# A change to a kernel

A Trainium2 kernel in Tile for eight cores. Each change is traced through the code before it is run; then its result is given, and at the end why.

## The inputs

From the reference program:

~~~python
D_MODEL = 1024
BATCH = 1
SEQ = 2048
DEPTH = 1
SSM_WIDTH = 512
SSM_GROUP = 16
SSM_GROUPS = SSM_WIDTH // SSM_GROUP
SSM_STATE = 64
ATT_HEADS = 8
ATT_HEAD_DIM = 64
ATT_WIDTH = ATT_HEADS * ATT_HEAD_DIM
KV_LATENT = 128
IDX_HEADS = 4
IDX_HEAD_DIM = 64
TOPK_MAX = 256
Q_BLOCK = 128
FFN_HIDDEN = ((-(-8 * D_MODEL // 3) + 255) // 256) * 256
IN_SIZES = (SSM_WIDTH, ATT_WIDTH, KV_LATENT, IDX_HEADS * IDX_HEAD_DIM, IDX_HEAD_DIM, IDX_HEADS, D_MODEL, D_MODEL)
D_IN = sum(IN_SIZES)
EPS = 1e-6
kernel_name = "hybrid_s5_dsa_swiglu_adaln"
~~~

The reference program's inputs, by name, type and shape, before any split over the cores:

~~~text
x: bfloat16 [1, 2048, 1024]
c: bfloat16 [1, 1024]
w_mod: bfloat16 [1, 1024, 6144]
b_mod: bfloat16 [1, 6144]
norm1_g: bfloat16 [1, 1024]
w_in: bfloat16 [1, 1024, 3524]
ssm_a_re: bfloat16 [1, 32, 64]
ssm_a_im: bfloat16 [1, 32, 64]
ssm_log_dt: bfloat16 [1, 32]
ssm_b_re: bfloat16 [1, 32, 64, 16]
ssm_b_im: bfloat16 [1, 32, 64, 16]
ssm_c_re: bfloat16 [1, 32, 16, 64]
ssm_c_im: bfloat16 [1, 32, 16, 64]
ssm_d: bfloat16 [1, 512]
w_ssm_glu: bfloat16 [1, 512, 2048]
b_ssm_glu: bfloat16 [1, 2048]
kv_norm_g: bfloat16 [1, 128]
idx_k_norm_g: bfloat16 [1, 64]
w_uk: bfloat16 [1, 128, 8, 64]
w_uv: bfloat16 [1, 128, 8, 64]
w_attn_proj: bfloat16 [1, 512, 1024]
w_out: bfloat16 [1, 1024, 1024]
norm2_g: bfloat16 [1, 1024]
w_ffn_gate: bfloat16 [1, 1024, 2816]
w_ffn_up: bfloat16 [1, 1024, 2816]
w_ffn_down: bfloat16 [1, 2816, 1024]
final_g: bfloat16 [1024]
~~~

## The kernel

This version passes the check below. Parts that the changes do not touch are left out, as marked.

~~~python
import math
import numpy as np
import concourse.bass as bass
from concourse import mybir
from concourse.replica_groups import PhysicalAddress, get_dma_mask_from_physical, logical_to_physical_core_id
F32 = mybir.dt.float32
BF16 = mybir.dt.bfloat16
F16 = mybir.dt.float16
ACT = mybir.ActivationFunctionType
OP = mybir.AluOpType
AX = mybir.AxisListType
CORES = ("core_a", "core_b", "hbm")
# ... lines 13 to 16 left out
TWO_PI = 2.0 * math.pi
D, HID, TOPK = 1024, 2816, 256
C_XS, C_Q, C_IX, C_GA = 0, 512, 1024, 1476
# ... lines 20 to 37 left out
def kernel(tc, ins, outs):
    nc = tc.nc
    out = outs[0]
    vec, act, pool, pe, sp = nc.vector, nc.scalar, nc.gpsimd, nc.tensor, nc.sync
    import contextlib
    st = contextlib.ExitStack()
    with st:
        cst = st.enter_context(tc.sbuf_pool(name="cst", bufs=1))
        sml = st.enter_context(tc.sbuf_pool(name="sml", bufs=2))
        wk = st.enter_context(tc.sbuf_pool(name="wk", bufs=2))
        big = st.enter_context(tc.sbuf_pool(name="big", bufs=1))
        ring = st.enter_context(tc.sbuf_pool(name="ring", bufs=1))
        phase = contextlib.ExitStack()
        st.enter_context(phase)
        def newpool(name):
            phase.close()
            return phase.enter_context(tc.sbuf_pool(name=name, bufs=1, reuse_waits="tile"))
        er = newpool("er")
        ps = st.enter_context(tc.psum_pool(name="ps", bufs=4))
        pl = st.enter_context(tc.psum_pool(name="pl", bufs=2))
        def T(shape, dt, name, p=cst, **kw):
            return p.tile(list(shape), dt, name=name, **kw)
        def mmps(name="mm"):
            return ps.tile([128, 512], F32, name=name, tag="mm")
        def allgather(dst, src, stream=None):
            with tc.collective(replica_groups=GROUPS, shared_outs=[dst], sems=1, stream=stream) as cc:
                (r,) = cc.sems
                n = len(src.shape) - 1
                f = " ".join("abcd"[:n])
                inc = cc.remote_dma_broadcast_einops(dst, src, remote_sem=r, repeat=f"R p {f} -> S p R {f}")
                cc.wait_inc(r, inc, acquire=[dst])
# ... lines 69 to 73 left out
                cc.wait_inc(r, inc, acquire=[dst])
        ET = mybir.EngineType
        start = contextlib.ExitStack()
        start.enter_context(tc.manual_schedule(engines={ET.PE, ET.Activation, ET.DVE, ET.Pool, ET.SP}))
        crw = T([8, 128], BF16, "crw")
        sp.dma_start(crw[:], ins["c"][0].rearrange("(k p) -> k p", p=128))
        pid = sp.partition_id()
        lvals = nc.inline_tensor(np.repeat(np.arange(8, dtype=np.float32)[:, None], 128, 1).reshape(8, 128, 1))
        lval = T([128, 1], F32, "lval")
        sp.dma_start(lval[:], lvals[bass.ds(pid, 1)].rearrange("o p f -> (o p) f"))
        wmod = T([128, 8, 768], BF16, "wmod", er, tag="w0")
        wmv = ins["w_mod"][0].rearrange("(k p) n -> p k n", p=128)
        sp.dma_start(wmod[:, 0:4], wmv[:, 0:4])
        act.dma_start(wmod[:, 4:8], wmv[:, 4:8])
        x_sb = T([128, 2, D], BF16, "x_sb", big)
        xv = ins["x"][0].rearrange("(t j l) d -> l j t d", l=8, j=128)
        sp.dma_start(x_sb[:], xv[bass.ds(pid, 1)].rearrange("o j t d -> (o j) t d"))
        def wview(name, c0=None, c1=None):
            v = ins[name][0]
            if c0 is not None:
                v = v[:, c0:c1]
            return v.rearrange("(k p) n -> p k n", p=128)
        wix = T([128, 8, N_IX], BF16, "wix", er)
        idf = T([128, 128], F32, "idf")
        pool.memset(idf[:], 0.0)
        pool.affine_select(out=idf[:], in_=idf[:], compare_op=OP.not_equal, fill=1.0, base=0,
                           pattern=[[-1, 128]], channel_multiplier=1)
        mhalf = T([128, 8], F32, "mhalf")
        pool.memset(mhalf[:], -0.5)
        ddB = T([128, 8, 256], F32, "ddB", er)
        pool.iota(ddB[:], pattern=[[1, 8], [8, 256]], base=-1024, channel_multiplier=-8,
                  allow_small_or_imprecise_dtypes=True)
        rows = T([46, 128], BF16, "rows")
        pool.dma_start(rows[24:30, :], ins["b_mod"][0].rearrange("(k p) -> k p", p=128))
        pool.dma_start(rows[8:16, :], ins["norm1_g"][0].rearrange("(k p) -> k p", p=128))
        pool.dma_start(rows[16:24, :], ins["norm2_g"][0].rearrange("(k p) -> k p", p=128))
        pool.dma_start(rows[30:46, :], ins["b_ssm_glu"][0].rearrange("(k p) -> k p", p=128))
        pool.dma_start(rows[0:8, :], ins["final_g"].rearrange("(k p) -> k p", p=128))
        def bcast(ap_1d, n, name):
            t = T([128, n], BF16, name)
            pool.dma_start(t[:], ap_1d.unsqueeze(0).broadcast_to([128, n]))
            return t
        gc = bcast(ins["kv_norm_g"][0], 128, "gc")
        gk = bcast(ins["idx_k_norm_g"][0], 64, "gk")
        def pt_(name, shape=(128, 4), p=cst):
            return T(list(shape), F32, name, p)
        def ptt(o, a, b, op):
            pool.tensor_tensor(out=o, in0=a, in1=b, op=op)
        def pts(o, a, s1, s2, o1, o2=None):
            if o2 is None:
# ... lines 124 to 139 stand in the diff
            v = ins[name][0].rearrange("(g s) " + pat + " -> s g " + pat, s=8)
            return v[bass.ds(pid, 1)].rearrange("o g " + pat + " -> (o g) " + pat)
        rws = T([12, 128], BF16, "rws")
        crow = T([64, 2, 2, 64], BF16, "crow")
        br = T([128, 4, 16], BF16, "br")
        bi = T([128, 4, 16], BF16, "bi")
        ldt = T([128, 4], BF16, "ldt")
        ldv = ins["ssm_log_dt"][0].rearrange("(g s) -> s g", s=8)[bass.ds(pid, 1)]
        sp.dma_start(ldt[:], ldv.broadcast_to([128, 4]))
        dre = mine("ssm_a_re", "p").unsqueeze(1).broadcast_to([4, 2, 64])
        dim_ = mine("ssm_a_im", "p").unsqueeze(1).broadcast_to([4, 2, 64])
        sp.dma_start(rws[0:4, :].rearrange("g (h p) -> g h p", h=2), dre)
        sp.dma_start(rws[4:8, :].rearrange("g (h p) -> g h p", h=2), dim_)
        dv = ins["ssm_d"][0].rearrange("(g s c) -> s g c", s=8, c=16)[bass.ds(pid, 1)].rearrange("o g c -> (o g) c")
        sp.dma_start(rws[8:12, :].rearrange("g (l c) -> g l c", l=8), dv.unsqueeze(1).broadcast_to([4, 8, 16]))
        for h in range(2):
            for bt, nm in ((br, "ssm_b_re"), (bi, "ssm_b_im")):
                sp.dma_start(bt[64 * h:64 * h + 64], mine(nm, "p c").rearrange("g p c -> p g c"))
        for i, nm in enumerate(("ssm_c_re", "ssm_c_im")):
            for g in range(4):
                sp.dma_start(crow[16 * g:16 * g + 16, i, 0, :], mine(nm, "c p")[g])
        idb = T([128, 128], BF16, "idb")
        vec.tensor_copy(idb[:], idf[:])
        ones_f = T([128, 128], F32, "ones_f")
        vec.memset(ones_f[:], 1.0)
        idh = T([128, 128], F16, "idh")
        vec.tensor_copy(idh[:], idf[:])
        ones_h = T([128, 128], F16, "ones_h")
        vec.memset(ones_h[:], 1.0)
        def rsqrt_pool(dst, src, w):
            pool.tensor_tensor(out=dst, in0=src, in1=mhalf[:, 0:w], op=OP.pow)
        tp = ps.tile([128, 512], BF16, name="tp", tag="mm")
        pe.transpose(tp[:, 0:8], crw[:, :], idb[0:8, 0:8])
        condf = T([128, 8], F32, "condf")
        act.activation(condf[:], tp[:, 0:8], ACT.Silu)
        cond2 = T([128, 8, 2], BF16, "cond2")
        vec.tensor_copy(cond2[:, :, 0], condf[:])
        vec.tensor_tensor(out=cond2[:, :, 1], in0=condf[:], in1=cond2[:, :, 0], op=OP.subtract)
        accA = T([128, 8, 128], F32, "accA", big)
        accB = T([128, 8, 256], F32, "accB", big, tag="accB")
        lvA = T([128, 1], F32, "lvA")
        vec.tensor_scalar(lvA[:], lval[:], -1024.0, None, op0=OP.add)
        ddd = T([128, 8, 128], F32, "ddd", er)
        dd2 = T([128, 8, 256], F32, "dd2", er)
        act.activation(dd2[:], ddB[:], ACT.Copy, scale=-DELTA * ACC)
        for acc, n, lv in ((accA, 128, lvA), (accB, 256, lval)):
            vec.tensor_scalar(acc[:], ddB[:, :, 0:n], lv[:, 0:1], NEG_S * ACC, op0=OP.is_gt, op1=OP.mult)
            if n == 128:
                vec.tensor_scalar(ddd[:], ddB[:, :, 0:n], 1024.0, -DELTA * ACC, op0=OP.add, op1=OP.mult)
                vec.tensor_tensor(out=acc[:], in0=acc[:], in1=ddd[:], op=OP.add)
        pms = []
        for kh in range(2):
            pm = pl.tile([128, 1024], F32, name="pm", tag="pb")
# ... lines 193 to 197 left out
        tp2 = ps.tile([128, 512], BF16, name="tp2", tag="mm")
# ... lines 199 to 205 left out
        vec.tensor_tensor(out=m6[:, 1], in0=m6[:, 0], in1=pms[1], op=OP.add)
        vec.tensor_tensor(out=mod6[:], in0=m6[:, 1, :, 0], in1=pvec[:, 24:30], op=OP.add)
        vec.tensor_tensor(out=mod6[:], in0=mod6[:], in1=m6[:, 1, :, 1], op=OP.add)
        mod = T([128, 8, 6], F32, "mod")
        allgather(mod[:], mod6[:])
# ... lines 211 to 215 left out
        edges = (-7.5 * DELTA, 2048.5 * DELTA)
        nedge = T([128, 2], F32, "nedge")
        cut4, edge4 = T([128, 4], F32, "cut4"), T([128, 4], F32, "edge4")
        for e in range(2):
            vec.memset(edge4[:, 2 * e:2 * e + 2], edges[e])
            for t in range(2):
                vec.memset(cut4[:, 2 * e + t:2 * e + t + 1], cuts[t])
        for e in range(2):
            vec.memset(nedge[:, e:e + 1], -edges[e])
        ssv = T([128, 2], F32, "ssv")
        sq = [T([128, D], BF16, f"sq{t}", er) for t in range(2)]
        rs1 = T([128, 2], F32, "rs1")
        xn = T([128, 2, D], F32, "xn", er)
        for t in range(2):
            act.activation(sq[t][:], x_sb[:, t, :], ACT.Square, accum_out=ssv[:, t:t + 1])
            vec.tensor_scalar(ssv[:, t:t + 1], ssv[:, t:t + 1], 1.0 / D, EPS, op0=OP.mult, op1=OP.add)
            rsqrt_pool(rs1[:, t:t + 1], ssv[:, t:t + 1], 1)
            vec.tensor_scalar(xn[:, t, :], x_sb[:, t, :], rs1[:, t:t + 1], None, op0=OP.mult)
        dtv = T([128, 4], F32, "dtv")
        act.activation(dtv[:], ldt[:], ACT.Exp)
        def wtile(name, shape, view, after=None, eng=vec):
            t = T(shape, BF16, name, ring, tag="w", bufs=RING)
            if after is not None:
                eng.tensor_copy(t[:, 0, 0:1], after)
            sp.dma_start(t[:], view)
            return t
        modf = mod[:].rearrange("p r i -> p (r i)")
        shift1, scale1, gate1 = modf[:, 0:8], modf[:, 8:16], modf[:, 16:24]
        shift2, scale2, gate2 = modf[:, 24:32], modf[:, 32:40], modf[:, 40:48]
        a1 = T([128, 8], F32, "a1")
        vec.scalar_tensor_tensor(out=a1[:], in0=scale1, scalar=1.0, in1=pvec[:, 8:16], op0=OP.add, op1=OP.mult)
        m24 = T([128, 24], BF16, "m24")
        for i, g_ in enumerate((gate1, gate2, fg)):
            vec.tensor_copy(m24[:, 8 * i:8 * i + 8], g_)
        a2 = T([128, 8], F32, "a2")
        vec.scalar_tensor_tensor(out=a2[:], in0=scale2, scalar=1.0, in1=pvec[:, 16:24], op0=OP.add, op1=OP.mult)
        gkm = T([128, 1], F32, "gkm")
        vec.tensor_reduce(out=gkm[:], in_=gk[:], axis=AX.X, op=OP.max, apply_absolute_value=True)
        uh = T([128, 8, 256], BF16, "uh", big)
        ul = T([128, 8, 256], BF16, "ul", er)
        pts_ = [pl.tile([128, 1024], F32, name="pix", tag="pb") for _ in range(2)]
        trs = {}
        def xtrans(t):
            for k in range(8):
                if t == 0 and k % 2 == 0:
                    tx = mmps("tx")
                    trs[k], trs[k + 1] = tx[:, 0:256], tx[:, 256:512]
                pe.transpose(trs[k][:, 128 * t:128 * t + 128], xn[:, t, 128 * k:128 * k + 128], idf[:])
        def proj(k):
            for t in range(2):
# ... lines 266 to 271 stand in the diff
        pe.matmul(svt, lhsT=rws[:, :], rhs=idb[0:12, 0:12], start=True, stop=True)
        xtrans(1)
        act.copy(svec[:], svt)
        trg = pt_("trg", (128, 4, 4, NP))
        are, aim = svec[:, 0:4], svec[:, 4:8]
        ar = pt_("ar", p=er)
        ptt(ar[:], are, dtv[:], OP.mult)
        tau = pt_("tau", p=er)
        ptt(tau[:], aim, dtv[:], OP.mult)
        pts(tau[:], tau[:], 1.0 / TWO_PI, None, OP.mult)
        rnd = pt_("rnd", p=er)
        pts(rnd[:], tau[:], MAGIC, MAGIC, OP.add, OP.subtract)
        ptt(tau[:], tau[:], rnd[:], OP.subtract)
        t8 = pt_("t8")
        pts(t8[:], tau[:], 8.0, None, OP.mult)
        pts(rnd[:], t8[:], MAGIC, MAGIC, OP.add, OP.subtract)
        ptt(t8[:], t8[:], rnd[:], OP.subtract)
        ang = pt_("ang", (128, 4, 4, NP), p=er)
        mg = pt_("mg", (128, 2, 4, NP))
        def outer(o, v, w):
            ptt(o, v.unsqueeze(1).broadcast_to([128, 4, NP]), w.unsqueeze(2).broadcast_to([128, 4, NP]), OP.mult)
        outer(ang[:, 0], nir[:], tau[:])
        outer(ang[:, 2], ni9[:], tau[:])
        for kd in (0, 2):
            pts(ang[:, kd], ang[:, kd], phi[:, kd // 2:kd // 2 + 1], None, OP.add)
        outer(mg[:, 0], nir[:], ar[:])
        outer(mg[:, 1], ni9[:], ar[:])
        for kd in (0, 2):
            pool.tensor_copy(ang[:, kd + 1], ang[:, kd])
            pts(ang[:, kd], ang[:, kd], 0.25, None, OP.add)
        angf = ang[:].rearrange("p a g n -> p (a g n)")
        rnd2 = pt_("rnd2", (128, 16 * NP), p=er)
        pts(rnd2[:], angf, MAGIC, MAGIC, OP.add, OP.subtract)
        ptt(angf, angf, rnd2[:], OP.subtract)
        lb = pt_("lb", (128, 2, 4))
        lba = pt_("lba", (128, 2, 4), p=er)
        pts(lba[:, 1], tau[:], 0.0, None, OP.add)
        pts(lba[:, 0], tau[:], 0.25, None, OP.add)
        lbr = pt_("lbr", (128, 2, 4), p=er)
        pts(lbr[:], lba[:], MAGIC, MAGIC, OP.add, OP.subtract)
        ptt(lba[:], lba[:], lbr[:], OP.subtract)
        pool.tensor_copy(crow[:, :, 1, :], crow[:, :, 0, :])
        for k in range(8):
            ut = T([128, 256], F32, "ut", wk, tag="w", bufs=11)
            act.activation(ut[:], trs[k], ACT.Identity, scale=a1[:, k:k + 1], bias=shift1[:, k:k + 1])
            vec.tensor_copy(uh[:, k, :], ut[:])
            vec.tensor_tensor(out=ul[:, k, :], in0=ut[:], in1=uh[:, k, :], op=OP.subtract)
            proj(k)
            if k == 3:
                wxs = wtile("wxs", [128, 8, 512], wview("w_in", C_XS, C_XS + 512), uh[:, 3, 0:1])
                wq = wtile("wq", [128, 8, 512], wview("w_in", C_Q, C_Q + 512), uh[:, 3, 0:1])
                wuk = T([128, 512], BF16, "wuk", big)
                sp.dma_start(wuk[:], ins["w_uk"][0].rearrange("c h d -> c (h d)"))
                wuv = T([128, 512], BF16, "wuv", big)
                sp.dma_start(wuv[:], ins["w_uv"][0].rearrange("c h d -> c (h d)"))
        act.activation(mg[:], mg[:], ACT.Exp)
        act.activation(trg[:].rearrange("p a g n -> p (a g n)"), angf, ACT.Sin, scale=TWO_PI)
        act.activation(lb[:], lba[:], ACT.Sin, scale=TWO_PI)
        vec.tensor_tensor(out=accB[:], in0=accB[:], in1=dd2[:], op=OP.add)
        xst = T([128, 4, 256], BF16, "xst", big, tag="xst")
        pxs = []
        def xs_proj(gp, g2):
            if g2 == 0:
                pxs.append(mmps("px"))
            g = 2 * gp + g2
            for k in range(8):
                pe.matmul(pxs[gp][:, 256 * g2:256 * g2 + 256], lhsT=wxs[:, k, 128 * g:128 * g + 128], rhs=uh[:, k, :], start=(k == 0), stop=(k == 7))
        def xs_copy(gp):
            act.copy(xst[:, 2 * gp:2 * gp + 2, :].rearrange("p a b -> p (a b)"), pxs[gp][:])
        xs_proj(0, 0)
        xs_proj(0, 1)
        kts = T([128, 256], F16, "kts", er)
        kvs = T([128, 512], F16, "kvs", er)
        stk, stc = T([128, 2], F32, "stk"), T([128, 2], F32, "stc")
        rk_, rc_ = T([128, 2], F32, "rk_"), T([128, 2], F32, "rc_")
        jq = T([128, 192], BF16, "jq")
        s8 = T([128, 2, 4], F32, "s8")
        r8 = T([128, 2, 4], F32, "r8")
        for t in range(2):
            act.activation(jq[:, 128:192], pts_[t][:, 384:448], ACT.Square, scale=0.125, accum_out=stk[:, t:t + 1])
        vec.tensor_scalar(stk[:], stk[:], EPS, None, op0=OP.add)
        rsqrt_pool(rk_[:], stk[:], 2)
        def q_squares(t):
            for h in range(4):
                act.activation(jq[:, 0:64], pts_[t][:, 128 + 64 * h:192 + 64 * h], ACT.Square, accum_out=s8[:, t, h:h + 1])
        q_squares(0)
        def inv_norm(t):
            vec.tensor_scalar(s8[:, t], s8[:, t], 1e-30, None, op0=OP.add)
            rsqrt_pool(r8[:, t], s8[:, t], 4)
        kth = ps.tile([128, 1024], F16, name="kth", tag="mm")
        kn = T([128, 2, 64], F32, "kn", sml)
        kc = T([128, 2, 128], F16, "kc", sml)
        cnf = T([128, 2, 128], F32, "cnf", er)
        for t in range(2):
            vec.scalar_tensor_tensor(out=kn[:, t], in0=pts_[t][:, 384:448], scalar=rk_[:, t:t + 1], in1=gk[:], op0=OP.mult, op1=OP.mult)
        q_squares(1)
        vec.tensor_copy(kc[:, :, 0:64], kn[:])
        vec.tensor_tensor(out=kc[:, :, 64:128], in0=kn[:], in1=kc[:, :, 0:64], op=OP.subtract)
        inv_norm(0)
        for t in range(2):
            pe.transpose(kth[:, 128 * t:128 * t + 128], kc[:, t], idh[:])
        act.copy(kts[:], kth[:, 0:256])
        for t in range(2):
            act.activation(jq[:, 0:128], pts_[t][:, 0:128], ACT.Square, scale=128.0 ** -0.5, accum_out=stc[:, t:t + 1])
        KT = T([128, 8, 256], F16, "KT", big, tag="KT")
        allgather(KT[:], kts[:])
        inv_norm(1)
        vec.tensor_scalar(stc[:], stc[:], EPS, None, op0=OP.add)
        rsqrt_pool(rc_[:], stc[:], 2)
        xs_proj(1, 0)
        qhl = T([128, 2, 4, 256], F16, "qhl", big, tag="qhl")
        qhT, qlT = qhl[:, 0], qhl[:, 1]
        qls = []
        def q_ops(t):
            qn = T([128, 4, 64], F32, "qn", sml)
            qh = T([128, 4, 2, 64], F16, "qh", sml)
            qnb = qn[:].unsqueeze(2).broadcast_to([128, 4, 2, 64])
            qlo = T([128, 4, 2, 64], F16, "qlo", sml)
            qls.append(qlo)
            def tr(src, dst):
                th = ps.tile([128, 512], F16, name="thq", tag="mm")
                for h in range(4):
                    pe.transpose(th[:, 128 * h:128 * h + 128], src[:, h].rearrange("p a b -> p (a b)"), idh[:])
                return lambda: act.copy(dst[:, :, 128 * t:128 * t + 128], th[:].rearrange("p (h q) -> p h q", h=4))
            return [lambda: vec.scalar_tensor_tensor(out=qn[:], in0=pts_[t][:, 128:384].rearrange("p (h d) -> p h d", d=64), scalar=QS,
                                                     in1=r8[:, t, :].unsqueeze(2).broadcast_to([128, 4, 64]), op0=OP.mult, op1=OP.mult),
                    lambda: vec.tensor_copy(qh[:], qnb),
                    lambda: (vec, pool)[t].tensor_tensor(out=qlo[:], in0=qnb, in1=qh[:], op=OP.subtract),
                    lambda: tr(qh, qhT), lambda: tr(qlo, qlT)]
        qa, qb = q_ops(0), q_ops(1)
        wrow = T([128, 2, 4], F32, "wrow")
        wa = T([128, 2, 4], F32, "wa", sml)
        wsum = T([128, 2], F32, "wsum", sml)
        wn = T([128, 2, 4], F32, "wn", sml)
        lo = T([128, 2], F32, "lo", sml)
        qa[0]()
        qa[1]()
        qa[3]()()
        qa[2]()
        vec.tensor_tensor(out=wa[:], in0=s8[:], in1=r8[:], op=OP.mult)
# ... lines 412 to 440 stand in the diff
        pw2 = T([128, NIT + 1], F32, "pw2")
        sp.dma_start(pw2[:], ptab[:, :])
        idx9 = T([128, 9], F32, "idx9")
        pool.iota(idx9[:], pattern=[[2, 9]], base=0, channel_multiplier=0, allow_small_or_imprecise_dtypes=True)
        mone = T([128, 4], F32, "mone")
# ... lines 446 to 456 stand in the diff
        pts(lo[:], lo[:], gkm[:, 0:1], 8.02 * QS / ACC, OP.mult, OP.mult)
# ... lines 458 to 484 stand in the diff
            tcp = ps.tile([128, 512], BF16, name="tcp", tag="mm")
# ... lines 486 to 498 stand in the diff
        m8 = pt_("m8", p=md)
        pool.tensor_copy(m8[:], mg[:, 1, :, 8])
        den = pt_("den", p=md)
        tq = pt_("tq", p=md)
        ptt(den[:], are, are, OP.mult)
# ... lines 504 to 517 stand in the diff
        def tiny(name, w=1):
            return T([128, w], F32, name, sml, tag=name, bufs=2)
        def countA(neg_thr, c, jk=jkA):
            act.activation(jk[:], accs[0], ACT.Sign, scale=1.0 / ACC, bias=neg_thr, accum_out=c)
        cs2 = T([128, 2, 2], F32, "cs2", sml)
        for e in range(2):
            countA(nedge[:, e:e + 1], cs2[:, e, 0:1])
        act.activation(lng[:, 0], lng[:, 1], ACT.Identity, bias=actc[:, 0:1])
        lnrs = {}
        for hf in (0, 1):
            lnrs[hf] = T([128, 4, 256], F32, f"lnr{hf}", md, tag=("lnr", "Ep")[hf])
            act.activation(lnrs[hf][:], lng[:, hf], ACT.Identity, bias=actc[:, 1:2])
            act.activation(lnrs[hf][:], lnrs[hf][:], ACT.Identity, bias=actc[:, 2:3])
        lm1 = pt_("lm1", p=md)
        pts(lm1[:], lb[:, 0], -1.0, None, OP.add)
        cre = pt_("cre", p=md)
        cim = pt_("cim", p=md)
        ptt(cre[:], lm1[:], are, OP.mult)
        ptt(tq[:], lb[:, 1], aim, OP.mult)
        ptt(cre[:], cre[:], tq[:], OP.add)
        ptt(cre[:], cre[:], den[:], OP.mult)
        ptt(cim[:], lb[:, 1], are, OP.mult)
        ptt(tq[:], lm1[:], aim, OP.mult)
        ptt(cim[:], cim[:], tq[:], OP.subtract)
        ptt(cim[:], cim[:], den[:], OP.mult)
        def bc16(a):
            return a.unsqueeze(2).broadcast_to([128, 4, 16])
        bbr = pt_("bbr", (128, 4, 16), p=md)
        bbi = pt_("bbi", (128, 4, 16), p=md)
        tb = pt_("tb", (128, 4, 16), p=md)
        ptt(bbr[:], br[:], bc16(cre[:]), OP.mult)
        ptt(tb[:], bi[:], bc16(cim[:]), OP.mult)
        ptt(bbr[:], bbr[:], tb[:], OP.subtract)
        ptt(bbi[:], bi[:], bc16(cre[:]), OP.mult)
        ptt(tb[:], br[:], bc16(cim[:]), OP.mult)
        ptt(bbi[:], bbi[:], tb[:], OP.add)
        WET = T([128, 4, 8, 16], BF16, "WET", md)
        WSWT = T([128, 4, 8, 16], BF16, "WSWT", md)
        WY = T([128, 4, 9, 16], BF16, "WY", md)
        WY2 = T([128, 4, 9, 16], BF16, "WY2", md)
        def pair(dst, n, terms, op):
            os_ = []
            for q, (kd, coef) in enumerate(terms):
                o = T([128, 4, 9, 16], F32, f"pr{q}", md, tag=f"pr{q}")
                ptt(o[:, :, 0:n, :], coef.unsqueeze(2).broadcast_to([128, 4, n, 16]),
                    trg[:, kd, :, 0:n].unsqueeze(3).broadcast_to([128, 4, n, 16]), OP.mult)
                os_.append(o[:, :, 0:n, :])
            ptt(dst[:], os_[0], os_[1], op)
        pair(WET, 8, ((0, bbr[:]), (1, bbi[:])), OP.subtract)
        X = T([128, 4, 256], BF16, "X", big, tag="X")
        alltoall(X[:].rearrange("p g j -> p (g j)"), xst[:].rearrange("p g j -> p (g j)"))
        pair(WSWT, 8, ((1, bbr[:]), (0, bbi[:])), OP.add)
        for hf in (0, 1):
            ptt(lng[:, hf], lng[:, hf], lnrs[hf][:], OP.subtract)
        pair(WY, 9, ((2, crt[:, 0]), (3, crt[:, 1])), OP.subtract)
        def f_cst():
            act.activation(cst_t[:], lng[:], ACT.Sin, scale=TWO_PI)
        CTt, STt = cst_t[:, 0], cst_t[:, 1]
        wide = T([128, 2048], F32, "wide", md)
        w16 = wide[:].bitcast(F16)
# ... lines 578 to 580 left out
        wukT = T([128, 4, 128], BF16, "wukT", md)
        qT = T([128, 4, 256], F16, "qT", md, tag="zc")
        qlat = T([128, 8, 256], F16, "qlat", big)
        qlv = qlat[:].rearrange("p (a b) j -> p a b j", b=2)
        def f_wuk():
            tw = ps.tile([128, 512], BF16, name="tw", tag="mm")
            for hp in range(4):
                pe.transpose(tw[:, 128 * hp:128 * hp + 128], wuk[:, 128 * hp:128 * hp + 128], idb[:])
            act.copy(wukT[:].rearrange("p a b -> p (a b)"), tw[:])
        def f_q(gp):
            pq = mmps("pq")
# ... lines 592 to 596 left out
            act.copy(qT[:, 2 * gp:2 * gp + 2, :].rearrange("p a b -> p (a b)"), pq[:])
        def f_ql(h2, hh):
            pa = mmps("pqa")
# ... lines 600 to 604 left out
        sga = T([128, 8, 256], BF16, "sga", big, tag="qhl")
        sgb = T([128, 8, 256], BF16, "sgb", big)
        pgs = {}
        def f_gmm(i):
            pgs[i] = pg = pl.tile([128, 1024], F32, name="pg", tag="pb")
            for f in range(4):
                for k in range(8):
                    pe.matmul(pg[:, 256 * f:256 * f + 256], lhsT=wg[i][:, k, 128 * f:128 * f + 128], rhs=uh[:, k, :],
# ... lines 613 to 616 left out
        gbc = T([128, 3, D], BF16, "gbc", big)
        mrow = T([24, 128], BF16, "mrow")
        def f_row():
            tpm = ps.tile([128, 512], BF16, name="tpm", tag="mm")
            pe.transpose(tpm[0:24, 0:128], m24[:], idb[:])
            act.copy(mrow[:], tpm[0:24, 0:128])
# ... lines 623 to 626 left out
        def f_we(src, nm):
            dst = T([128, 4, 128], BF16, nm, md, tag="wsw" if nm == "WSW" else nm)
            wes[nm] = dst
            tt_ = ps.tile([128, 512], BF16, name="tt_", tag="mm")
            for g in range(4):
                pe.transpose(tt_[:, 128 * g:128 * g + 128], src[:, g].rearrange("p l c -> p (l c)"), idb[:])
            act.copy(dst[:].rearrange("p g m -> p (g m)"), tt_[:])
        ss = {}
        WT = T([128, 4, 128], BF16, "WT", md)
        def f_toep():
            fpad = T([128, 4, 240], BF16, "fpad", md)
            ypad = T([128, 4, 256], BF16, "ypad", md)
# ... lines 639 to 642 left out
            ss["dgd"] = dgd = T([128, 4, 128], BF16, "dgd", md, tag="dgd")
            for g in range(4):
                pts(dgd[:, g, :], idf[:], svec[:, 8 + g:9 + g], None, OP.mult)
            pool.tensor_copy(fpad[:, :, 112:128], WET[:, :, 7, :])
            pool.tensor_copy(ypad[:, :, 128:256], WY[:, :, 0:8, :].rearrange("p g l c -> p g (l c)"))
        def f_ptz():
            (fpad, ypad), dgd = ss["pads"], ss["dgd"]
            ptz = pl.tile([128, 1024], F32, name="ptz", tag="pb")
# ... lines 651 to 655 left out
            act.copy(WT[:].rearrange("p g m -> p (g m)"), ptz[:, 0:512])
        def f_ep(gp):
            if gp == 0:
                ss["Ep"] = T([128, 4, 256], F32, "Ep", md, tag="Ep")
                ss["Zs"] = T([128, 4, 256], F32, "Zs", md, tag="lnr")
                pool.memset(ss["Zs"][:, :, 0:1], 0.0)
            pe1, pe2 = mmps("pe1"), mmps("pe2")
# ... lines 663 to 667 left out
            t1 = T([128, 512], F32, "t1", md, tag="rl", bufs=RLB)
            ev = ss["Ep"][:, sl].rearrange("p a b -> p (a b)")
# ... lines 670 to 672 left out
        def f_zs(gp):
            Ep, Zs = ss["Ep"], ss["Zs"]
            for g in (2 * gp, 2 * gp + 1):
                vec.tensor_tensor_scan(out=Zs[:, g, 1:256], data0=m8[:, g:g + 1].broadcast_to([128, 255]), data1=Ep[:, g, 0:255],
                                       initial=0.0, op0=OP.mult, op1=OP.add)
            if gp == 0:
                ss["zc"] = T([128, 4, 256], BF16, "zc", md, tag="zc")
                ss["zsn"] = T([128, 4, 256], BF16, "zsn", md, tag="zsn")
# ... lines 681 to 685 left out
        gy = T([128, 4, 256], BF16, "gy", big, tag="xst")
        def f_y(gp):
            py = mmps("py")
# ... lines 689 to 708 left out
        vec.tensor_tensor(out=lt_[:], in0=csf, in1=cut4[:], op=OP.is_lt)
        vec.tensor_tensor(out=ge[:], in0=csf, in1=cut4[:], op=OP.is_ge)
        for m6_, on, big_ in ((m6lo, lt_, NEG), (m6hi, ge, -NEG)):
            vec.scalar_tensor_tensor(out=m6_[:, 0:2].rearrange("p e t -> p (e t)"), in0=on[:], scalar=big_, in1=edge4[:], op0=OP.mult, op1=OP.add)
        vec.tensor_reduce(out=lo2[:], in_=m6lo[:].rearrange("p e t -> p t e"), axis=AX.X, op=OP.max)
        vec.tensor_reduce(out=hi2[:], in_=m6hi[:].rearrange("p e t -> p t e"), axis=AX.X, op=OP.min)
        vec.tensor_tensor(out=wd2[:], in0=hi2[:], in1=lo2[:], op=OP.subtract)
        wts = [T([128, NIT + 1], F32, f"wt{t}", sml, bufs=1) for t in range(2)]
        wt1 = wts[1]
        tt1 = tiny("ttB")
        vec.scalar_tensor_tensor(out=tt1[:], in0=wd2[:, 1:2], scalar=0.5, in1=lo2[:, 1:2], op0=OP.mult, op1=OP.add)
        vec.scalar_tensor_tensor(out=ttA[:], in0=wd2[:, 0:1], scalar=-0.5, in1=lo2[:, 0:1], op0=OP.mult, op1=OP.subtract)
# ... lines 721 to 740 left out
        for i in range(NIT):
# ... lines 742 to 758 left out
            if ib == NST - 1:
# ... lines 760 to 774 left out
                if i + 1 < NIT:
                    wt = T([128, NIT + 1], F32, "wtB", sml, bufs=1)
# ... lines 777 to 784 left out
        mbA = T([128, 1024], BF16, "mbA", big)
        mbB = T([128, 2048], BF16, "mbB", big)
        mbs = (mbA, mbB)
        counts = {}
        def finish(t):
# ... lines 790 to 802 left out
            def count(i):
                jk = jkA if t == 1 else T([128, 1024], BF16, "jkC", at, tag="hn", bufs=2)
                act.activation(jk[:], accs[t][:, 1024 * i:1024 * i + 1024], ACT.Sign, scale=1.0 / ACC, bias=nhi[:, 0:1], accum_out=c[:, i:i + 1])
# ... lines 806 to 809 left out
            else:
                y = T([128, 1024], F32, "yA", big, tag="KT")
# ... lines 812 to 848 left out
        wglu = [wtile(f"wglu{i}", [128, 2, 2048], wview("w_ssm_glu")[:, 2 * i:2 * i + 2, :]) for i in range(2)]
        wap = wtile("wap", [128, 4, 1024], wview("w_attn_proj"))
        wo = [wtile(f"wo{i}", [128, 4, 1024], wview("w_out")[:, 4 * i:4 * i + 4, :]) for i in range(2)]
        GY = T([128, 4, 256], BF16, "GY", big, tag="X")
        alltoall(GY[:].rearrange("p g j -> p (g j)"), gy[:].rearrange("p g j -> p (g j)"))
        yss = T([128, 8, 256], BF16, "yss", big)
# ... lines 855 to 857 left out
        def glu(f):
            pv = mmps("pv")
            for half in range(2):
                for g in range(4):
                    c0 = 1024 * half + 128 * f
                    pe.matmul(pv[:, 256 * half:256 * half + 256], lhsT=wglu[g // 2][:, g % 2, c0:c0 + 128], rhs=GY[:, g, :],
                              start=(g == 0), stop=(g == 3))
            sg = T([128, 256], F32, "sg", wk, tag="w", bufs=11)
            act.activation(sg[:], pv[:, 256:512], ACT.Tanh, scale=0.5, bias=hb[:, f:f + 1])
            sv = T([128, 256], F32, "sv", wk, tag="w", bufs=11)
            act.activation(sv[:], pv[:, 0:256], ACT.Identity, bias=pvec[:, 30 + f:31 + f])
            svs[f] = (sg, sv)
        svs = {}
        def glu_gate(f):
            sg, sv = svs.pop(f)
# ... lines 873 to 875 left out
        def logits_half(n, hf):
# ... lines 877 to 879 left out
            pb = pl.tile([128, 1024], F32, name="pb", tag="pb")
            for q2 in range(2):
                r0 = (hf * 2 + q2) * rsl
                pe.matmul(pb[:, 512 * q2:512 * q2 + 512], lhsT=qlat[:, h, 128 * t:128 * t + 128],
                          rhs=cT[:, r0:r0 + rsl, 0:w], start=True, stop=True)
            hs[n].setdefault("pb", []).append(pb)
        heads = [(t, h) for t in (1, 0) for h in range(8)]
        hs = [{} for _ in heads]
# ... lines 888 to 894 left out
        for _ in finB:
# ... lines 896 to 900 left out
        at = newpool("at")
        attT = T([128, 4, 256], BF16, "attT", big)
        pairs, oTs = {}, {}
        def a_mask(n):
            t, h = heads[n]
            o = hs[n]["o"] = 1024 * (n % 2) if t == 0 else 0
            ng = hs[n - 1]["ng"] if o else T([128, 2048], F32, "ng", at, tag="ng", bufs=2)
            m0 = -NEG
            for hf, pb in enumerate(hs[n]["pb"]):
                m1 = T([128, 1], F32, "m1", sml, tag="m1", bufs=6)
                vec.tensor_tensor_reduce(out=ng[:, o + 1024 * hf:o + 1024 * hf + 1024], in0=pb[:], in1=mbs[t][:, 1024 * hf:1024 * hf + 1024],
                                         scale=-1.0, scalar=m0, op0=OP.add, op1=OP.min, accum_out=m1[:])
                m0 = m1[:, 0:1]
            hs[n].update(ng=ng, m=m0)
        def a_exp(n):
            t, h = heads[n]
            tot = 1024 * (t + 1)
            if n % 2 == 0:
                pairs[n // 2] = dict(Z=T([128, 2], F32, "Z", sml, tag="Z", bufs=3), PT=T([128, 16, 2, 128], F16, "PT", at, tag="PT", bufs=2))
            o = hs[n]["o"]
            P = hs[n - 1]["P"] if o else T([128, 2048], F16, "P", at, tag="P", bufs=2)
            act.activation(P[:, o:o + tot], hs[n]["ng"][:, o:o + tot], ACT.Exp, scale=-1.0, bias=hs[n]["m"],
                           accum_out=pairs[n // 2]["Z"][:, n % 2:n % 2 + 1])
            hs[n]["P"] = P
        def a_trans(n):
            t, h = heads[n]
            hs[n]["tr"] = []
            for k8 in range(t + 1):
                tr = ps.tile([128, 8, 128], F16, name="tr", tag="mm")
                o = hs[n]["o"] + 1024 * k8
                for j in range(8):
                    pe.transpose(tr[:, j, :], hs[n]["P"][:, o + 128 * j:o + 128 * j + 128], idh[:])
                hs[n]["tr"].append(tr)
        def a_evict(n, dve=False):
            t, h = heads[n]
            for k8, tr in enumerate(hs[n]["tr"]):
# ... lines 937 to 939 left out
                else:
                    act.copy(o, tr[:])
        def a_sums(p):
            z = pairs[p]
            vec.reciprocal(z["Z"][:], z["Z"][:])
            dgz = T([128, 2, 128], F16, "dgz", sml)
            for i in range(2):
                pool.tensor_scalar(dgz[:, i, :], idh[:], z["Z"][:, i:i + 1], None, op0=OP.mult)
            z["dgz"] = dgz
        def a_bcast(p):
            z = pairs[p]
            z["pz"] = pz = mmps("pz")
            pe.matmul(pz[:, 0:256], lhsT=ones_h[:], rhs=z["dgz"][:].rearrange("p h q -> p (h q)"), start=True, stop=True)
            z["zb"] = T([128, 256], F32, "zb", at, tag="zb", bufs=2)
        def a_zcopy(p):
            z = pairs[p]
            act.copy(z["zb"][:], z["pz"][:, 0:256])
        def a_values(p):
# ... lines 958 to 960 left out
            z["po"] = po = mmps("po")
            for kt in range(nkt):
                cw = cN[:, kt, 0, :] if t == 0 else cN[:, kt // 2, kt % 2, :]
                pe.matmul(po[:, 0:256], lhsT=cw, rhs=z["PT"][:, kt].rearrange("p h q -> p (h q)"), start=(kt == 0), stop=(kt == nkt - 1))
        def a_scale(p):
            t = heads[2 * p][0]
            z = pairs[p]
            if t not in oTs:
                oTs[t] = T([128, 8, 128], F16, "oT", at, tag="oT", bufs=2)
# ... lines 970 to 972 left out
        def a_out(t):
            pu = mmps("pu")
# ... lines 975 to 977 left out
            act.copy(attT[:, :, 128 * t:128 * t + 128], pu[:].rearrange("p (a q) -> p a q", a=4))
        mg_ = T([128, 8, 256], BF16, "mrg", at)
        h = T([128, 2, D], F32, "h", big, tag="accB")
        u2s = [T([128, 4, 256], BF16, "u2a", big, tag="KT"), T([128, 4, 256], BF16, "u2b", big, tag="qhl")]
# ... lines 982 to 986 left out
        def m_pp(t):
            ms["pp"] = {f: mmps("pp") for f in ((0, 4, 6) if t == 0 else (0, 4))}
# ... lines 989 to 1002 left out
        def m_wo(t, c0, c1):
            b0 = 512 * (c0 // 512) if t == 1 else c0
            if c0 == b0:
                ms[t, b0] = pl.tile([128, 1024], F32, name="pw", tag="pb") if t == 1 else mmps("pw")
# ... lines 1007 to 1015 left out
        def m_sq(t, q, c0, c1):
            sqh = T([128, 768], BF16, "sqh", at, tag="sqh")
            act.activation(sqh[:, 0:c1 - c0], h[:, t, c0:c1], ACT.Square, scale=D ** -0.5, accum_out=ms["v", t][:, q:q + 1])
        def m_norm(t):
# ... lines 1020 to 1023 left out
            hn = T([128, D], BF16, "hn", at, tag="hn", bufs=2)
            if t == 1:
                act.activation(hn[:], h[:, t, :], ACT.Copy, scale=r[:, 0:1])
# ... lines 1027 to 1029 left out
        def m_u2t(t):
            ms["tu"] = []
            for a in range(2):
                tu = ps.tile([128, 512], BF16, name="tu", tag="mm")
# ... lines 1034 to 1036 left out
        def m_u2e(t):
            for k in range(8):
                o, i_ = u2(k, 128 * t, 128 * t + 128), ms["tu"][k // 4][:, 128 * (k % 4):128 * (k % 4) + 128]
                if (k >= 4) != (t == 1):
                    act.activation(o, i_, ACT.Identity, scale=a2[:, k:k + 1], bias=shift2[:, k:k + 1])
                else:
                    vec.tensor_scalar(o, i_, a2[:, k:k + 1], shift2[:, k:k + 1], op0=OP.mult, op1=OP.add)
        def gup(ch):
            w = T([128, 2, 8, 256], BF16, "wgu", ring, tag="w", bufs=RING)
# ... lines 1046 to 1049 left out
        for s in range(16):
# ... lines 1051 to 1060 left out
            if s == 1:
                stepA_count(T([128, 1024], BF16, "jkC", at, tag="hn", bufs=2))
# ... lines 1063 to 1121 left out
        hid1 = T([128, 2 * NPRE, 128], BF16, "hid1", big, tag="xst")
        def ffn1(i):
            pf = mmps("pf")
# ... lines 1125 to 1128 left out
            sl_ = T([128, 256], F32, "sl_", wk, tag="w", bufs=11)
            act.activation(sl_[:, 0:128], pf[:, 0:128], ACT.Silu)
            act.copy(sl_[:, 128:256], pf[:, 128:256])
# ... lines 1132 to 1155 left out
        for ch in range(11):
            wg_ = wgu[ch] if ch < NPRE else gup(ch)
            c1 = 128 if ch < NPRE else 256
            for i2 in range(2):
                pf = mmps("pf")
# ... lines 1161 to 1164 left out
                sl_ = T([128, 256], F32, "sl_", wk, tag="w", bufs=11)
# ... lines 1166 to 1168 left out
        for i in range(6):
            kn_ = 4 if i < 5 else 2
            w = T([128, 4, D], BF16, "wd", ring, tag="w", bufs=RING)
# ... lines 1172 to 1177 left out
        for t in range(2):
            for c0, c1 in cols[t]:
                pd = mmps("pd")
# ... lines 1181 to 1184 left out
        def tail(t, ob):
            hf = T([128, D], F32, "hf", lt, tag="hf", bufs=2)
# ... lines 1187 to 1189 left out
            for i, (c0, c1) in enumerate(cols[t]):
                cs = slice(c0, c1)
                tmp = T([128, 512], F32, "tgl", lt, bufs=2)
                vec.tensor_tensor(out=tmp[:, 0:c1 - c0], in0=pds[t][i][:, 0:c1 - c0], in1=gbc[:, 1, cs], op=OP.mult)
                vec.tensor_tensor(out=h[:, t, cs], in0=tmp[:, 0:c1 - c0], in1=h[:, t, cs], op=OP.add)
                if i >= n - 2:
                    a = 0 if i == n - 2 else c0
                    act.activation(sqt[:, 0:c1 - a], h[:, t, a:c1], ACT.Square, scale=D ** -0.5, accum_out=v[:, i - n + 2:i - n + 3])
# ... lines 1198 to 1201 left out
            for i, o in enumerate(ob):
                src = hf[:, osz[t] * i:osz[t] * i + osz[t]]
                if i % 2:
                    act.activation(o[:], src, ACT.Copy, scale=r[:, 0:1])
# ... lines 1206 to 1233 left out
~~~

## The check

Each version is built for the chip and then run in the instruction-level simulator with its race detector on. The run must end, and the outputs must be finite and agree with the reference within bounds. A version can fail by a data race, a semaphore race, a deadlock, NaN or inf, wrong values, a read of memory that it has not written, or a refusal by the build. The simulator fills memory that was never written with NaN and refuses most reads of bytes that still belong to an earlier tile. Tile gives a tile its slot at its first write; tiles of one tag take their slots in the order in which the code first writes them, while other ready work may be reordered; a deadlock over slots is found when the kernel is built.

## Change 1, to the kernel above

~~~diff
--- before.py
+++ after.py
@@ -124,16 +124,6 @@
                 pool.tensor_scalar(o, a, s1, None, op0=o1)
             else:
                 pool.tensor_scalar(o, a, s1, s2, op0=o1, op1=o2)
-        ni9 = pt_("ni9", (128, 9), p=er)
-        pool.iota(ni9[:], pattern=[[1, 9]], base=0, channel_multiplier=0, allow_small_or_imprecise_dtypes=True)
-        phi = pt_("phi", (128, 2), p=er)
-        pool.memset(phi[:], 0.0)
-        pool.memset(phi[64:128, 0:1], -0.25)
-        pool.memset(phi[64:128, 1:2], 0.25)
-        NP = 9
-        nir = pt_("nir", (128, NP), p=er)
-        pool.iota(nir[:], pattern=[[-1, NP]], base=7, channel_multiplier=0, allow_small_or_imprecise_dtypes=True)
-        pool.memset(nir[:, 8:9], 0.0)
         pool.memset(wix[:, 0, 0:1], 0.0)
         sp.dma_start(wix[:], wview("w_in", C_IX, C_IX + N_IX))
         def mine(name, pat):
@@ -266,6 +256,16 @@
                 for i, u in enumerate((uh, ul)):
                     pe.matmul(pts_[t][:, 0:N_IX], lhsT=u[:, k, 128 * t:128 * t + 128], rhs=wix[:, k, :],
                               start=(k == 0 and i == 0), stop=(k == 7 and i == 1))
+        ni9 = pt_("ni9", (128, 9), p=er)
+        pool.iota(ni9[:], pattern=[[1, 9]], base=0, channel_multiplier=0, allow_small_or_imprecise_dtypes=True)
+        phi = pt_("phi", (128, 2), p=er)
+        pool.memset(phi[:], 0.0)
+        pool.memset(phi[64:128, 0:1], -0.25)
+        pool.memset(phi[64:128, 1:2], 0.25)
+        NP = 9
+        nir = pt_("nir", (128, NP), p=er)
+        pool.iota(nir[:], pattern=[[-1, NP]], base=7, channel_multiplier=0, allow_small_or_imprecise_dtypes=True)
+        pool.memset(nir[:, 8:9], 0.0)
         svec = T([128, 12], F32, "svec")
         svt = pts_[1][:, 512:524]
         xtrans(0)
@@ -412,29 +412,21 @@
         qb[0]()
         for t in range(2):
             vec.tensor_tensor(out=wa[:, t, :], in0=wa[:, t, :], in1=pts_[t][:, 448:452], op=OP.mult)
+        qb[1]()
         qa[4]()()
         xs_proj(1, 1)
         xs_copy(0)
+        qb[2]()
         for t in range(2):
             act.activation(cnf[:, t], pts_[t][:, 0:128], ACT.Copy, scale=rc_[:, t:t + 1])
         pool.tensor_tensor(out=kvs[:, 256:512].rearrange("p (t c) -> p t c", t=2), in0=cnf[:], in1=gc[:].unsqueeze(1).broadcast_to([128, 2, 128]), op=OP.mult)
-        cth = ps.tile([128, 1024], F16, name="cth", tag="mm")
-        for t in range(2):
-            pe.transpose(cth[:, 128 * t:128 * t + 128], kvs[:, 256 + 128 * t:384 + 128 * t], idh[:])
-        act.copy(kvs[:, 0:256], cth[:, 0:256])
-        kv = T([128, 8, 512], F16, "kv", big)
-        allgather(kv[:], kvs[:])
-        cT = kv[:, :, 0:256]
-        cN = kv[:, :, 256:512].rearrange("p r (t c) -> p r t c", t=2)
         vec.tensor_reduce(out=wsum[:], in_=wa[:], axis=AX.X, op=OP.add, apply_absolute_value=True)
-        qb[1]()
         vec.tensor_scalar(wsum[:], wsum[:], gkm[:, 0:1], 8.5, op0=OP.mult, op1=OP.mult)
         vec.tensor_scalar(wsum[:], wsum[:], 1e-30, None, op0=OP.add)
         vec.reciprocal(wsum[:], wsum[:])
         for t in range(2):
             vec.tensor_scalar(wrow[:, t, :], wa[:, t, :], wsum[:, t:t + 1], SPAN * ACC / QS, op0=OP.mult, op1=OP.mult)
-        qb[2]()
-        wg = [wtile(f"wg{i}", [128, 8, 512], wview("w_in", C_GA + 512 * i, C_GA + 512 * (i + 1)), KT[:, 0, 0:1], pool) for i in range(4)]
+        wg = [wtile(f"wg{i}", [128, 8, 512], wview("w_in", C_GA + 512 * i, C_GA + 512 * (i + 1)), KT[:, 0, 0:1]) for i in range(4)]
         wgv, wuv_ = wview("w_ffn_gate"), wview("w_ffn_up")
         wdv = ins["w_ffn_down"][0].rearrange("(k p) n -> p k n", p=128)
         ptab = nc.inline_tensor(np.repeat((2.0 ** -np.arange(NIT + 1, dtype=np.float32))[None], 128, 0))
@@ -446,11 +438,6 @@
         pool.memset(mone[:], -1.0)
         m6lo, m6hi = T([128, 3, 2], F32, "m6lo"), T([128, 3, 2], F32, "m6hi")
         md = newpool("md")
-        lng = T([128, 2, 4, 256], F32, "lng", md)
-        nio = pt_("nio", (128, 256), p=md)
-        pool.iota(nio[:], pattern=[[1, 256]], base=0, channel_multiplier=0, allow_small_or_imprecise_dtypes=True)
-        for g in range(4):
-            pts(lng[:, 1, g, :], nio[:], t8[:, g:g + 1], None, OP.mult)
         pts(wn[:], wrow[:], 0.0, None, OP.min)
         ptt(wn[:, :, 0:2], wn[:, :, 0:2], wn[:, :, 2:4], OP.add)
         ptt(lo[:], wn[:, :, 0], wn[:, :, 1], OP.add)
@@ -458,27 +445,30 @@
         pts(m6lo[:, 2], lo[:], -(2.0 ** -10) * SPAN, None, OP.add)
         pts(m6hi[:, 2], lo[:], (1.0 - 2.0 ** -10) * SPAN, None, OP.add)
         tiles = ((accA, 128, 1024), (accB, 256, 2048))
-        def score(t, s0=0, s1=99):
-            step = -1
+        steps = [0]
+        def score(t, h, r0, on_pool=False):
             acc, n, tot = tiles[t]
             rs_ = 512 // n
-            for h, r0 in [(h, r0) for q in range(8 - 2 * rs_, -1, -2 * rs_) for h in range(4) for r0 in (q, q + rs_)]:
-                step += 1
-                if not s0 <= step < s1:
-                    continue
-                pi = mmps("pi") if step % 2 == 0 else pl.tile([128, 1024], F32, name="pi", tag="pb")[:, 0:512]
-                kr = KT[:, r0:r0 + rs_, 0:n]
-                pv = pi if step % 2 else pi[:]
-                pe.matmul(pv, lhsT=qhT[:, h, 128 * t:128 * t + 128], rhs=kr, start=True, stop=False)
-                pe.matmul(pv, lhsT=qlT[:, h, 128 * t:128 * t + 128], rhs=kr, start=False, stop=True)
+            steps[0] += 1
+            pi = mmps("pi")[:] if steps[0] % 2 else pl.tile([128, 1024], F32, name="pi", tag="pb")[:, 0:512]
+            kr = KT[:, r0:r0 + rs_, 0:n]
+            pe.matmul(pi, lhsT=qhT[:, h, 128 * t:128 * t + 128], rhs=kr, start=True, stop=False)
+            pe.matmul(pi, lhsT=qlT[:, h, 128 * t:128 * t + 128], rhs=kr, start=False, stop=True)
+            av = acc[:, r0:r0 + rs_, :].rearrange("p r j -> p (r j)")
+            if on_pool:
+                rl = T([128, 4, 256], F32, "rlp", md, tag=("lnr", "Ep")[h % 2])[:, 0:2].rearrange("p a b -> p (a b)")
+                act.activation(rl, pi, ACT.Relu)
+                pool.tensor_scalar(rl, rl, wrow[:, t, h:h + 1], None, op0=OP.mult)
+                pool.tensor_tensor(out=av, in0=av, in1=rl, op=OP.add)
+            else:
                 rl = T([128, 512], F32, "rl", md, tag="rl", bufs=RLB)
-                act.activation(rl[:], pv, ACT.Relu)
-                av = acc[:, r0:r0 + rs_, :].rearrange("p r j -> p (r j)")
-                if t == 1 and r0 == 6:
-                    act.activation(rl[:], rl[:], ACT.Copy, scale=wrow[:, t, h:h + 1])
-                    pool.tensor_tensor(out=av, in0=av, in1=rl[:], op=OP.add)
-                else:
-                    vec.scalar_tensor_tensor(out=av, in0=rl[:], scalar=wrow[:, t, h:h + 1], in1=av, op0=OP.mult, op1=OP.add)
+                act.activation(rl[:], pi, ACT.Relu)
+                vec.scalar_tensor_tensor(out=av, in0=rl[:], scalar=wrow[:, t, h:h + 1], in1=av, op0=OP.mult, op1=OP.add)
+        todo = [(0, h, r0) for h in range(4) for r0 in (0, 4)] + [(1, h, 4) for h in range(4)]
+        todo += [(1, h, r0) for h in range(4) for r0 in (0, 2)]
+        def score_n(n):
+            for _ in range(n):
+                score(*todo.pop(0))
         crt = pt_("crt", (128, 2, 4, 16), p=md)
         crn = pt_("crn", (128, 2, 4, 16), p=md)
         def ctab(i):
@@ -486,13 +476,35 @@
             pe.transpose(tcp[:, 0:64], crow[:, i].rearrange("p a b -> p (a b)"), idb[0:64, 0:64])
             act.copy(crt[:, i].rearrange("p g c -> p (g c)"), tcp[:, 0:64])
             act.mul(crn[:, i].rearrange("p g c -> p (g c)"), tcp[:, 0:64], -1.0)
-        score(0, 0, 2)
-        qb_copies = [qb[3](), qb[4]()]
-        score(0, 2, 4)
-        qb_copies[0]()
-        score(0, 4, 6)
-        qb_copies[1]()
-        score(0, 6)
+        score_n(1)
+        for f in [qb[3](), qb[4]()]:
+            f()
+        score_n(1)
+        cth = ps.tile([128, 1024], F16, name="cth", tag="mm")
+        for t in range(2):
+            pe.transpose(cth[:, 128 * t:128 * t + 128], kvs[:, 256 + 128 * t:384 + 128 * t], idh[:])
+        act.copy(kvs[:, 0:256], cth[:, 0:256])
+        kv = T([128, 8, 512], F16, "kv", big)
+        allgather(kv[:], kvs[:])
+        cT = kv[:, :, 0:256]
+        cN = kv[:, :, 256:512].rearrange("p r (t c) -> p r t c", t=2)
+        score(1, 0, 6, True)
+        score_n(4)
+        score(1, 1, 6, True)
+        score_n(4)
+        score(1, 2, 6, True)
+        xs_copy(1)
+        score_n(4)
+        score(1, 3, 6, True)
+        ctab(0)
+        score_n(3)
+        ctab(1)
+        score_n(3)
+        lng = T([128, 2, 4, 256], F32, "lng", md)
+        nio = pt_("nio", (128, 256), p=md)
+        pool.iota(nio[:], pattern=[[1, 256]], base=0, channel_multiplier=0, allow_small_or_imprecise_dtypes=True)
+        for g in range(4):
+            pts(lng[:, 1, g, :], nio[:], t8[:, g:g + 1], None, OP.mult)
         for hf in range(2):
             ptt(trg[:, 2 * hf:2 * hf + 2], trg[:, 2 * hf:2 * hf + 2], mg[:, hf].unsqueeze(1).broadcast_to([128, 2, 4, NP]), OP.mult)
         ptt(lb[:], lb[:], mg[:, 1, :, 1].unsqueeze(1).broadcast_to([128, 2, 4]), OP.mult)
@@ -504,14 +516,6 @@
         ptt(tq[:], aim, aim, OP.mult)
         ptt(den[:], den[:], tq[:], OP.add)
         pool.tensor_tensor(out=den[:], in0=den[:], in1=mone[:], op=OP.pow)
-        score(1, 0, 2)
-        xs_copy(1)
-        score(1, 2, 6)
-        score(1, 6, 7)
-        ctab(0)
-        score(1, 7, 10)
-        ctab(1)
-        score(1, 10)
         accs = [a[:].rearrange("p r j -> p (r j)") for a in (accA, accB)]
         cst_t = lng
         jkA = T([128, 1024], BF16, "jkA", md, tag="rl", bufs=RLB)
~~~

### Trace

1. The diff, hunk by hunk.
 - Hunks 1 and 2: `ni9`, `phi`, `NP`, `nir` (pool `er`, engine Pool) move below `proj`.
 - Hunk 3a: `qb[1]` and `qb[2]` are issued earlier. The `cth` transposes, the `kvs[:, 0:256]` copy, `kv` and its `allgather` leave this place.
 - Hunk 3b: the `wg` touch copies go from Pool to `vec` (tag "w" of `ring`).
 - Hunk 4: `lng` and `nio` leave the start of `md`.
 - Hunk 5: `score` takes `(t, h, r0, on_pool)`, with a `todo` list. The Pool path uses `rlp` on tags "lnr" and "Ep", and PSUM tags "mm" and "pb" alternate.
 - Hunk 6: the new order. `cth`, `kvs` and the `kv` gather follow two scores, then `xs_copy(1)`, `ctab`, `lng`.
 - Hunk 7: the old scores of t=1 are removed.

2. Hunks 1 and 2. The first printed use of `NP` outside the moved lines is `trg = pt_("trg", (128, 4, 4, NP))`, after the new definition. `outer` and the `phi[:, kd // 2:...]` reads come later still. All are Pool reads after Pool writes on tracked tiles, and `er` is open at that point. Closed for the printed lines.

3. `qb[1]` and `qb[2]`. Does `qb[1]` read an unwritten `qn`? `qb[0]()` stands just above and writes it. `qb[2]` subtracts `qh` on Pool (the t=1 entry of `(vec, pool)[t]`), all in SBUF. `qb[3]` and `qb[4]` read `qh` and `qlo` later. Closed by the unchanged `qb[0]()` line.

4. `wg` on `vec`. `eng.tensor_copy(t[:, 0, 0:1], after)` makes `vec` wait for KT's gather and for a ring slot. The tiles are `wxs`, `wq`, then four `wg`. With five slots `wg3` takes `wxs`'s slot, whose last readers `xs_proj(1, 1)` were issued earlier on PE. RING is in left-out lines. With four slots `wg3` would need `wq`, whose reader `f_q` follows the scores; then the old Pool order would have stalled too, since Pool work for `r0 == 6` also came before `f_q`. KT is needed by the next `vec` scores anyway. No cycle is seen here.

5. `score` counts. `todo` holds 8 + 4 + 8 = 20 entries; the `score_n` calls ask for 1+1+4+4+4+3+3 = 20. For t=0, `rs_` = 4 and r0 is 0 or 4 over four heads. For t=1, `rs_` = 2: r0 = 4, 0, 2 from `todo`, and r0 = 6 from four explicit calls. Each quarter of `accB` gets each head once. Shapes: `kr` is 4×128 or 2×256 = 512 columns, one bank. The tallies agree.

6. PSUM in `score`. Step 1 is odd, so `mmps("pi")`; step 2 uses "pb". The `pts_` tiles on "pb" have their last readers in `wa` and `cnf`, issued earlier. "mm" has four slots: px1 holds one until `xs_copy(1)`, then pi1 and the two `thq` of qb fill the rest; px0 is freed by `xs_copy(0)`. `cth` takes pi1's slot after the first Relu or a `thq` slot after its copy, and ACT issues those before it needs `cth`. Later `pi` tiles rotate through the other three. No wait closes on itself.

7. The Pool path. `rlp` is [128,4,256] F32 and its slice [:, 0:2] gives 512 columns. Heads 0 and 2 use "lnr", heads 1 and 3 "Ep", one slot each. Head 2's Relu waits for head 0's Pool add, which needs nothing later. Pool reads only SBUF; the PSUM read is ACT's. `lnrs` takes the same tags afterwards. The `qhT` half for t=1 is written by the `f()` calls before `score(1, 0, 6, True)`. Legal and ordered.

8. The moved gather. Who owns `kvs` when it is used? The definition is unchanged: `kvs = T([128, 512], F16, "kvs", er)`. Before the change all its uses (`pool.tensor_tensor(out=kvs[:, 256:512]...)`, the transposes, `act.copy(kvs[:, 0:256], ...)` and `allgather(kv[:], kvs[:])`) stood ahead of `md = newpool("md")`. Now only the first does.

9. `newpool` runs `phase.close()` and then enters a new pool, so `md = newpool("md")` exits `er`. After that line the new code reads `kvs[:, 256 + 128 * t:384 + 128 * t]` on PE, writes `kvs[:, 0:256]` on ACT, and has the remote broadcast read all of `kvs`. These accesses touch a tile whose pool context has ended, and its space is offered to `md` tiles. No printed line moves `kvs` to `cst` or `big`.

10. Could another form of `kvs` rescue it? No later line rebinds the name. Do other `er` tiles outlive the close in the printed code? `kts`, `cnf`, `ul`, `dd2`, `ang`, `lba` all end earlier; `trg`, `mg`, `lb`, `t8` are in `cst`. The code respects the boundary elsewhere: after `at` opens, `stepA_count` is given a fresh "jkC" rather than the `md` tile `jkA`.

11. What form does the failure take? If the builder ends the tile with its context, the first transpose of `cth` names a released tile and is refused while building. If release waited for the late accessors, an `md` tile over those bytes would wait for the gather. A cycle would then need a tile such as the first `rl` to overlap `kvs`. But about 56 KB of `er` tiles are declared before `kvs` (`wmod` 12288, `wix` 7232, `ddB` 8192, `ddd` 4096, `dd2` 8192, `sq` 4096, `xn` 8192, `ul` 4096 bytes), while only `rl` is written before the gather's reads. Overlap is therefore not shown. If the bytes were simply reassigned, a stale or foreign read is possible.

12. The rest. `ctab` still follows `crt` and `crn`. The readers of `cT` and `cN` are the later attention steps. No fault.

13. Weighing. The one fault found is certain in the text: `kvs` of the closed pool `er` is read and written after `newpool("md")`. A build refusal is met first, ahead of a possible slot deadlock or foreign read. Some chance remains that late use is accepted because the bytes are not yet reused. The forecast is a refusal by the build.

Verdict before the run: the build refuses it (chance of passing: 23 in 100).

### Result

The version deadlocked.

~~~text
concourse.bass_interp.DeadlockException: Deadlock detected!
Tile cth_637 (needed by I-638, InstMatmult from kernel.py::485) is waiting for a slot of tag 'mm' of pool 'ps' (bufs=4); all of that tag's slots are held by pi_613, px_520, thq_619, thq_624.
If the tiles on a line above must be live at the same time, raise bufs= for their tag or give some of them another tag.
Core 0, ins I-601, BassTilePoolBoundary (release boundary of pool er) from kernel.py::53 deadlocked waiting for instruction I-638, InstMatmult from kernel.py::485 to complete in instruction I-601
Core 0, ins I-601, BassTilePoolBoundary (release boundary of pool er) from kernel.py::53 deadlocked waiting for instruction I-639, InstMatmult from kernel.py::485 to complete in instruction I-601
Core 0, ins I-601, BassTilePoolBoundary (release boundary of pool er) from kernel.py::53 deadlocked waiting for instruction I-640, InstTensorCopy from kernel.py::486 to complete in instruction I-601
Core 0, ins I-601, BassTilePoolBoundary (release boundary of pool er) from kernel.py::53 deadlocked waiting for instruction I-644, InstRemoteDMABroadcastHostgenTriggerAnt from kernel.py::67 to complete in instruction I-601
Core 0, ins I-601, BassTilePoolBoundary (release boundary of pool er) from kernel.py::53 deadlocked waiting for instruction I-5343, BassTileRelease from test.py::544 to start in instruction I-601
Core 0, ins I-602, BassTilePoolBoundary (alloc boundary of pool md) from kernel.py::54 deadlocked waiting for instruction I-601, BassTilePoolBoundary (release boundary of pool er) from kernel.py::53 to start in instruction I-602
Core 0, ins I-617, InstActivation from kernel.py::465 deadlocked waiting for instruction I-602, BassTilePoolBoundary (alloc boundary of pool md) from kernel.py::54 to complete in instruction I-617
[cut]
~~~

## Trying a fix

Step 9 found it: I-601, the release of `er`, waits for I-638 to I-640 and I-644, the late uses of `kvs`; I-617, the Relu holding pi_613, waits for `md`. `kvs` needs a pool that stays open; tag "w" of `wk` has equally large slots, eleven, with eight taken by `ut`.

~~~diff
--- before.py
+++ after.py
@@ -342,5 +342,5 @@
         xs_proj(0, 1)
         kts = T([128, 256], F16, "kts", er)
-        kvs = T([128, 512], F16, "kvs", er)
+        kvs = T([128, 512], F16, "kvs", wk, tag="w", bufs=11)
         stk, stc = T([128, 2], F32, "stk"), T([128, 2], F32, "stc")
         rk_, rc_ = T([128, 2], F32, "rk_"), T([128, 2], F32, "rc_")
~~~

The release of `er` no longer depends on `cth` or the gather, so the first Relu can run and free pi_613. `kvs` takes 1024 bytes per partition, exactly one slot of tag "w", and is the ninth tile of eleven, so no space is added. No other printed `er` tile is used after `md` opens. A fault hidden behind this deadlock, such as a ring slot set by the left-out RING, remains the main risk. Chance of passing: 83 in 100.

The patched version passed the check.

The run confirms that the check passes with `kvs` outside `er`; the patched version was not run on a chip. The patch cures the fault for the check and keeps every reordering of the change. It gives up one of the eleven "w" slots of `wk` while `kvs` lives. The forecast's worry about the left-out `RING` was a guess, and no deadlock came of it. No hunk was tested alone, and no other printed place needs mending.

## Why change 1 failed

The rule, from the message: the release boundary of `er` waits for every access to its tiles, and `md` opens only after it. A use of `kvs` issued after `newpool("md")` is therefore safe only if it waits on nothing that writes an `md` tile. In the original kernel all uses of `kvs` stood above that line, so the boundary never waited for a score.

On a chip. The build stops while the instructions are being ordered, so no program exists and nothing reaches a chip.

The trace in hindsight. Steps 8 and 9 found the right lines, but step 11 chose the wrong consequence. It supposed that "the first transpose of `cth` names a released tile and is refused", or that a cycle needs an overlap of bytes: "Overlap is therefore not shown". The boundary waits for late accessors of the whole pool, so the 56384 bytes summed from step 11's list decide nothing.

Step 6 is also false: "`cth` takes pi1's slot after the first Relu" and "No wait closes on itself". It named the slot holders rightly, yet did not ask where that Relu writes. The printed `rl = T([128, 512], F32, "rl", md, ...)` puts its output in the pool that waits on `kvs`. Joining step 6 to step 9 gives the cycle. Step 6's other way out, "a `thq` slot after its copy", did not open either: both copies stand after that Relu in the code's order on ACT, and the message still shows both `thq` tiles holding their slots. If ACT keeps its written order there, the cycle closes even without the slot, because `act.copy(kvs[:, 0:256], ...)` follows that Relu on ACT.

Step 13 ranked the slot deadlock below a refusal. The foreign read it feared did not occur in this build, and the patched version removes its premise, since `kvs` then lies in `wk`.

To carry over. When uses of a tile move below the line that closes its pool and opens the next, check whether they depend, through a slot or the engine's order, on work that writes the new pool. Here the new pool's opening waited for those very uses.
